# A change to a kernel

A Trainium2 kernel in raw Bass. Each change is traced through the code before it is run; then its result is given, and at the end why.

## The inputs

From the reference program:

~~~python
D_MODEL = 2048
BATCH = 1
SEQ = 512
DEPTH = 1
GLA_HEADS = 4
GLA_KEY_WIDTH = D_MODEL // 2
GLA_VAL_WIDTH = D_MODEL
GLA_DK = GLA_KEY_WIDTH // GLA_HEADS
GLA_DV = GLA_VAL_WIDTH // GLA_HEADS
GLA_GATE_RANK = 16
GLA_GATE_NORMALIZER = 16.0
GLA_CHUNK = 64
CONV_CHANNELS = D_MODEL
CONV_KERNEL = 31
PEER_HEADS = 8
PEER_N_KEYS = 128
PEER_N_EXPERTS = PEER_N_KEYS * PEER_N_KEYS
PEER_DKEY = 256
PEER_HALF = PEER_DKEY // 2
PEER_TOPK = 16
PEER_TOKEN_BLOCK = 128
EPS = 1e-6
IN_SIZES = (GLA_KEY_WIDTH, GLA_KEY_WIDTH, GLA_VAL_WIDTH, GLA_VAL_WIDTH,
            GLA_GATE_RANK, GLA_GATE_RANK, 2 * CONV_CHANNELS, D_MODEL, D_MODEL)
IN_WIDTH = 2 * GLA_KEY_WIDTH + 2 * GLA_VAL_WIDTH + 2 * GLA_GATE_RANK + 2 * CONV_CHANNELS + 2 * D_MODEL
kernel_name = "hybrid_gla_conformer_peer_encoder"
_drawn_inputs = setup_inputs
def setup_inputs(seed: int = 0) -> dict:
    key = jax.random.key(seed)
    ks = jax.random.split(key, 24)
    L, D = DEPTH, D_MODEL
    def nrm(k, shape, scale):
        return jax.random.normal(k, shape, jnp.float32) * scale
    return {
        "x": nrm(ks[0], (BATCH, SEQ, D), 1.0),
        "norm1_g": 1.0 + nrm(ks[1], (L, D), 0.02),
        "w_in": nrm(ks[2], (L, D, IN_WIDTH), D ** -0.5),
        "gla_gk_fwd_w": nrm(ks[3], (L, GLA_GATE_RANK, GLA_KEY_WIDTH), GLA_GATE_RANK ** -0.5),
        "gla_gk_fwd_b": nrm(ks[4], (L, GLA_KEY_WIDTH), 0.1),
        "gla_gk_bwd_w": nrm(ks[5], (L, GLA_GATE_RANK, GLA_KEY_WIDTH), GLA_GATE_RANK ** -0.5),
        "gla_gk_bwd_b": nrm(ks[6], (L, GLA_KEY_WIDTH), 0.1),
        "gla_onorm_g": 1.0 + nrm(ks[7], (L, GLA_HEADS, GLA_DV), 0.02),
        "gla_w_o": nrm(ks[8], (L, GLA_VAL_WIDTH, D), GLA_VAL_WIDTH ** -0.5),
        "conv_w": nrm(ks[9], (L, CONV_KERNEL, CONV_CHANNELS), CONV_KERNEL ** -0.5),
        "conv_b": nrm(ks[10], (L, CONV_CHANNELS), 0.01),
        "conv_ln_g": 1.0 + nrm(ks[11], (L, CONV_CHANNELS), 0.02),
        "conv_ln_b": nrm(ks[12], (L, CONV_CHANNELS), 0.01),
        "conv_w_pw2": nrm(ks[13], (L, CONV_CHANNELS, D), CONV_CHANNELS ** -0.5),
        "w_out": nrm(ks[14], (L, D, D), D ** -0.5),
        "norm2_g": 1.0 + nrm(ks[15], (L, D), 0.02),
        "peer_w_q": nrm(ks[16], (L, D, PEER_HEADS * PEER_DKEY), D ** -0.5),
        "peer_keys": nrm(ks[17], (L, PEER_HEADS, 2, PEER_N_KEYS, PEER_HALF), PEER_HALF ** -0.5),
        "peer_u": nrm(ks[18], (L, PEER_N_EXPERTS, D), D ** -0.5),
        "peer_v": nrm(ks[19], (L, PEER_N_EXPERTS, D), PEER_HEADS ** -0.5),
        "final_norm_g": 1.0 + nrm(ks[20], (D,), 0.02),
    }
def setup_inputs(seed=0):
    import zlib
    import numpy as np
    out = dict(_drawn_inputs(seed))
    spreads = {}
    factors = {'gla_gk_fwd_b': 3.084,
     'gla_gk_bwd_b': 3.06,
     'gla_onorm_g': 46.358,
     'conv_b': 4.042,
     'conv_ln_g': 40.974,
     'conv_ln_b': 80.518,
     'final_norm_g': 23.715,
     'norm2_g': 15.858}
    for name, (base, spread) in spreads.items():
        noise = np.random.default_rng([zlib.crc32(name.encode()), seed]).standard_normal(out[name].shape)
        drawn = base * np.exp(spread * noise) if base else spread * noise
        out[name] = __import__('jax').numpy.asarray(drawn.astype(out[name].dtype))
    for name, factor in factors.items():
        out[name] = (out[name] * factor).astype(out[name].dtype)
    return out
~~~

## The kernel

This version passes the check below. Parts that the changes do not touch are left out, as marked.

~~~python
import concourse.bass as bass
from concourse import mybir
from contextlib import ExitStack
import numpy as np
P = 128
F32 = mybir.dt.float32
U32 = mybir.dt.uint32
I32 = mybir.dt.int32
ALU = mybir.AluOpType
ACT = mybir.ActivationFunctionType
AX = mybir.AxisListType
D = 2048
T = 512
KT = D // P
NB = T // P
# ... lines 16 to 23 left out
PH = 8
NK = 128
TOP = 16
# ... lines 27 to 64 left out
SIDE = 3 * PH
STEPS = 2 * PH * TOP
SLOTS = 4
# ... lines 68 to 97 left out
class Chain:
    def __init__(self, eng, sem):
        self.eng, self.sem, self.n = eng, sem, 0
# ... lines 101 to 111 left out
    def step(self, ins):
        self.mark(ins)
        self.wait()
# ... lines 115 to 117 left out
def hybrid_block(nc, x, x_t, col_rows, w_in, w_v, w_ga, w_gb, w_gk, gk_f_w, gk_b_w, onorm_g, w_o, w_oq, w_pw2, w_pwq, w_out, norm2_g, w_q,
# ... lines 119 to 122 left out
    with ctx:
        def sb(name, shape, dt=F32):
            return ctx.enter_context(nc.sbuf_tensor(name, shape, dt))
        def sem(name):
            return ctx.enter_context(nc.semaphore(name))
        def view(t, off, *shape):
            n = 1
            for s in shape:
                n *= s
            a = t[:, off:off + n]
            if len(shape) == 2:
                a = a.rearrange("p (a b) -> p a b", b=shape[1])
            elif len(shape) == 3:
                a = a.rearrange("p (a b c) -> p a b c", b=shape[1], c=shape[2])
            return a
        arena_h = sb("arena_h", [P, KT * T])
        arena_o = sb("arena_o", [P, KT * T])
        YB = KT * T
        YB = KT * T
        RU, MG = YB, YB + 2 * SLOTS * D
        SG = MG + 4096
        arena_c = sb("arena_c", [P, SG + 1932])
# ... lines 145 to 148 left out
        small = sb("small", [P, 64])
# ... lines 150 to 156 left out
        x2 = view(arena_o, 0, KT, T)
# ... lines 158 to 187 left out
        gbc_o = take(D)
# ... lines 189 to 210 left out
        sgb1 = view(arena_c, MG, KT, P)
        mgT1 = hT[:, :, 0:P]
        qh1 = view(arena_c, SG + 1596, 2, P)
        s_1 = view(arena_c, MG, 2, PH, NK)
        sigm2 = view(arena_c, SG + 1200, 2, T2)
        mgT2 = hT[:, :, 0:T2]
        h2T2 = view(arena_h, 2 * D, KT, T2)
        gbc2_2 = view(arena_h, D, D)
        junk2 = view(arena_h, 0, KT, P)
        qh2 = view(arena_c, SG + 1200, 2, T2)
        junk_h = hT[:, :, 0:P]
        s_2 = view(arena_c, MG, 2, NB2, NK)
        uv_row = [view(arena_c, RU + s * 2 * D, 2 * D) for s in range(SLOTS)]
# ... lines 224 to 227 left out
        gbc2 = view(arena_c, MG, D)
        keysT = view(arena_c, MG + 2048, 2 * PH, NK)
        qh0 = view(arena_c, MG, 2, P)
# ... lines 231 to 246 left out
        work_00, end = topk_work(MG + 1280, 1, cand=view(arena_c, MG + 768, TOP * TOP),
                                 cand2=view(arena_c, MG + 1024, TOP * TOP),
                                 onehot=view(arena_c, MG + 1792, 1, TOP, TOP))
        assert end <= MG + 1792
        REST = PH - 1
# ... lines 252 to 255 left out
        half = REST * TOP
        work_0 = dict(vals=spare(0, 0, 2 * REST, TOP), s_rep=(spare(1, 0, NK), spare(1, NK, NK)),
                      best=spare(2, 0, REST, TOP), pa=spare(2, half, REST, TOP), pb=spare(3, 0, REST, TOP),
                      ia=spare(3, half, REST, TOP), ib=spare(4, 0, REST, TOP), ee=spare(4, half, REST, TOP),
                      idxf=spare(5, 0, 2 * REST, TOP), es=spare(5, 2 * half, REST),
                      idx_u=spare(6, 0, 2 * REST, TOP).bitcast(U32), pos_u=spare(7, 0, REST, TOP).bitcast(U32),
                      pos_a=spare(7, half, REST, TOP).bitcast(U32),
                      pos_b=view(arena_c, MG + 256, REST, TOP).bitcast(U32),
                      cand=work_00["cand"], cand2=work_00["cand2"],
                      onehot=cv[:, 0:REST, 2 * P:4 * P].rearrange("p h (a b) -> p h a b", b=TOP))
        work_1, end = topk_work(SG, 1, cand=view(arena_c, SG + 600, TOP * TOP),
                                cand2=view(arena_c, SG + 856, TOP * TOP),
                                onehot=view(arena_c, SG + 856, 1, TOP, TOP))
        assert end <= SG + 600
        work_2, end = topk_work(SG, NB2, cand=view(arena_c, MG + 512, TOP * TOP),
                                cand2=view(arena_c, MG + 768, TOP * TOP),
                                onehot=view(arena_c, MG + 1024, NB2, TOP, TOP))
        assert end <= SG + 1200
        diag1 = cols[:].rearrange("p k r -> p (k r)")[:, 0:SLOTS * P].rearrange("p (s f) -> p s f", f=P)
        HAD = 16 * STEPS // SLOTS
        def slot_of(n):
            return uv_row[n % SLOTS]
        def landed(n):
            return uv_ready[n % SLOTS], 16 * (n // SLOTS + 1)
        idx_cur2 = view(arena_c, SG + 1760, 2, TOP).bitcast(U32)
        diag = view(arena_h, 2 * D, SLOTS, P)
        act_u2 = view(arena_h, 2 * D + 512, 2, TOP)
# ... lines 283 to 290 stand in the diff
        x_in = [sem(f"x_in{b}") for b in range(NB)]
        cols_in = sem("cols_in")
        small_in = sem("small_in")
        gkw_in = sem("gkw_in")
        gbc_in = sem("gbc_in")
        wgk_in = sem("wgk_in")
        wgk_gain = sem("wgk_gain")
# ... lines 298 to 375 left out
        uv_ready = [sem(f"uv_ready{s}") for s in range(SLOTS)]
        dotted2 = sem("dotted2")
        uv_used = sem("uv_used")
        act2_done = sem("act2_done")
        diag_ready = sem("diag_ready")
        fin_bank = sem("fin_bank")
        fin_part = sem("fin_part")
        fin_sum = sem("fin_sum")
# ... lines 384 to 389 stand in the diff
        out_d = out[0].rearrange("(b p) d -> b p d", p=P)
        def block_of(a, b):
            return a[:, :, bass.ds(b * P, P)]
        def by_tile(a):
            return a.rearrange("p (k j) -> p k j", j=P)
        def slot_all(n):
            return wring[:, (n % RING) * TILE:(n % RING + 1) * TILE]
# ... lines 397 to 409 left out
        def _(sp):
            sp.dma_start(cols[:], col_rows).then_inc(cols_in, 16)
            sp.dma_start(wgk, w_gk).then_inc(wgk_in, 16)
            for c in range(4):
                sp.dma_start(hT[:, 4 * c:4 * c + 4, :], x_t[:, 4 * c:4 * c + 4, :]).then_inc(x_in[c], 16)
            def load(n, i, per, src):
                hold(sp, w_used, i * per + (n + 1), sp_passed)
                sp.dma_start(slot_all(n), src).then_inc(w_in_slot[n % RING], 16)
# ... lines 418 to 420 left out
            with sp.Fori(0, HEADS) as h:
# ... lines 422 to 424 left out
            def pair_loads(first, w_gate, o_gate, w_val, o_val):
                with sp.Fori(0, KT // 2) as i:
                    loads(first, i, 4, w_gate, i * 2 + o_gate, 2)
                    loads(first + 2, i, 4, w_val, i * 2 + o_val, 2)
            def row_loads(first, w, o):
                with sp.Fori(0, KT // 4) as i:
# ... lines 431 to 433 left out
            def group_loads(first, w_gate, w_val):
                with sp.Fori(0, KT // 4) as i:
# ... lines 436 to 443 left out
            with sp.Fori(0, 4) as j:
# ... lines 445 to 447 left out
            with sp.Fori(0, 3) as j:
# ... lines 449 to 456 left out
            row_loads(SB_GB1, w_in, WGB)
            row_loads(SB_PW1, w_pw2, 0)
            row_loads(SB_OUT1, w_out, 0)
            row_loads(SB_WQ1, w_q, 0)
            pair_loads(SB_MA2, w_in, WGA, w_o, 0)
            pair_loads(SB_MB2, w_in, WGB, w_pw2, 0)
            row_loads(SB_OUT2, w_out, 0)
# ... lines 464 to 474 stand in the diff
            G = nc.gpsimd
            G.memset(ident[:], 0.0).then_inc(const_step, 1)
            pool.wait_ge(const_step, 1)
            G.affine_select(out=ident[:], in_=ident[:], compare_op=ALU.not_equal, fill=1.0, base=0,
                            pattern=[[-1, P]], channel_multiplier=1).then_inc(consts, 1)
            G.memset(ones_d, 1.0 / D).then_inc(consts, 1)
            G.memset(later, 1.0).then_inc(const_step, 1)
# ... lines 482 to 500 left out
            def pair_gathers(idx_sem, idx, idx_first, first):
                with pool.Fori(0, PH // 2) as i:
                    for m in range(2):
                        hold(pool, idx_sem, i * 2 + (idx_first + m + 1), pool_passed)
                        for k in range(TOP):
                            n = m * TOP + k
                            at = bass.IndirectOffsetOnAxis(ap=idx[:, m, k:k + 1], axis=0)
                            hold(pool, uv_used, i * 2 * TOP + (first + n + 1), pool_passed)
                            s = n % SLOTS
                            pool.indirect_dma_start(out=uv_row[s], out_offset=None, in_=uv_tab, in_offset=at)\
# ... lines 511 to 514 left out
        def _(act):
            A = nc.scalar.activation
            for c in range(4):
                act.wait_ge(x_in[c], 16)
                A(sq_x[:, 4 * c:4 * c + 2, :], hT[:, 4 * c:4 * c + 2, :], ACT.Square).then_inc(n1_sq, 1)
            act.wait_ge(n1_ms, 1)
            A(rstd_x, rstd_x, ACT.Sqrt).then_inc(n1_root, 1)
            act.dma_start(gbc_o, onorm_g.rearrange("a h e -> a (h e)").broadcast_to([P, D])).then_inc(gbc_in, 16)
            with act.Fori(0, HEADS) as h:
                act.dma_start(gkw[0:RANK, :], gk_f_w[0][:, bass.ds(h * DK, DK)]).then_inc(gkw_in, 16)
                act.dma_start(gkw[32:32 + RANK, :], gk_b_w[0][:, bass.ds(h * DK, DK)]).then_inc(gkw_in, 16)
                for n in range(4):
                    act.wait_ge(q_mm, h * 4 + (n + 1))
                    dst = qT[:, n, :] if n < 2 else kT[:, n - 2, :]
                    A(dst, ps[n][:], ACT.Copy, scale=DK ** -0.5 if n < 2 else 1.0).then_inc(q_ev, 1)
                for u in range(4):
# ... lines 531 to 535 left out
                    A(t_abs, t_abs, ACT.Exp, scale=-1.0).then_inc(z_exp, 1)
# ... lines 537 to 539 left out
                    A(t_e, t_d, ACT.Exp, scale=1.0 / 16 if fwd else -1.0 / 16).then_inc(z_dec, 1)
                    A(dec[:, u, 0:3], dif[:, 0:3], ACT.Exp, scale=1.0 / 16).then_inc(z_dec, 1)
                    act.wait_ge(z_dec, h * 12 + (3 * u + 2))
                    A(t_d, t_d, ACT.Exp, scale=-1.0 / 16 if fwd else 1.0 / 16).then_inc(z_dec, 1)
                    act.wait_ge(z_qk, h * 4 + (u + 1))
                for b in range(NB):
                    act.wait_ge(v_mm, h * 4 + (b + 1))
                    A(v_tok[:, b, :], ps[b][:], ACT.Copy).then_inc(v_ev, 1)
                for j in range(NB):
                    act.wait_ge(sc_mm, h * 4 + (j + 1))
                    A(pair_w[:, j, :], ps[4 + j][:], ACT.Copy).then_inc(sc_ev, 1)
                def ot_out(c):
                    act.wait_ge(ot_tr, h * 4 + (c + 1))
                    A(oT[:, bass.ds(h * 4, 4), c * P:c * P + P],
                      ps[6 + c % 2][:].rearrange("p (m t) -> p m t", t=P), ACT.Copy).then_inc(ot_ev, 1)
                for c in range(NB):
# ... lines 556 to 558 left out
                    A(t_abs, o_bank(c)[:], ACT.Square, accum_out=small[:, 16 + c:17 + c]).then_inc(o_sum, 1)
                    act.wait_ge(o_ms, h * 4 + (c + 1))
                    A(small[:, 24 + c:25 + c], small[:, 20 + c:21 + c], ACT.Sqrt).then_inc(o_root, 1)
# ... lines 562 to 574 left out
            act.dma_start(gbc2, norm2_g.broadcast_to([P, D])).then_inc(gbc_in, 16)
# ... lines 576 to 586 left out
            for g in range(4):
                act.wait_ge(ln0["xc"], g + 1)
                A(sq0[:, 4 * g:4 * g + 4, :], cv[:, 4 * g:4 * g + 4, 0:P], ACT.Square).then_inc(ln0["sq"], 1)
            group_gate0(0)
            act.wait_ge(ln0["ms"], 1)
            A(root0, rstd0, ACT.Sqrt).then_inc(ln0["root"], 1)
            def ln_out(ln, t, lo, hi):
                A(cv[:, t, lo:hi], cv[:, t, lo:hi], ACT.Silu, bias=cols[:, t, R_LB:R_LB + 1],
                  scale=cols[:, t, R_LG:R_LG + 1]).then_inc(ln["act"], 1)
# ... lines 596 to 601 left out
            act.dma_start(block_of(x2, 0), by_tile(x_d[0])).then_inc(x_in[0], 16)
            for n in range(4, 8):
                group_gate0(n)
            for g in range(4):
                act.wait_ge(mg0_tr, g + 1)
                A(mgT0[:, 4 * g:4 * g + 4, :], by_tile(ps[2 + g][:]), ACT.Copy).then_inc(mg0_ev, 1)
            def norm2_sum(b, sq):
                A(sq, block_of(x2, b), ACT.Square, accum_out=small[:, 32 + b:33 + b]).then_inc(n2_sum, 1)
            def norm2_root(b):
                act.wait_ge(n2_ms, b + 1)
                A(small[:, 40 + b:41 + b], small[:, 36 + b:37 + b], ACT.Sqrt).then_inc(n2_root, 1)
            def norm2_out(b):
                for g in range(4):
# ... lines 615 to 617 left out
                    A(dst[:, 4 * g:4 * g + 4, :],
                      ps[n % 8][:].rearrange("p (k t) -> p k t", t=P), ACT.Copy).then_inc(n2_ev, 1)
            def queries_out(hg, m, nb, qh):
                for c in range(2):
                    act.wait_ge(pq_mm, hg * 2 + (c + 1))
                    A(qh[:, c, 0:nb * P], ps[4 * m + c][:, 0:nb * P], ACT.Copy).then_inc(pq_ev, 1)
            def scores_out(hg, m, nb, scores, scale=1.0):
                for c in range(2):
                    act.wait_ge(s_mm, hg * 2 + (c + 1))
                    A(scores(c), ps[4 * m + 2 + c][:, 0:nb * NK].rearrange("p (b n) -> p b n", n=NK),
                      ACT.Copy, scale=scale).then_inc(s_ev, 1)
# ... lines 629 to 634 left out
            def expert(U, k, dots=dotted, ahead=0):
# ... lines 636 to 639 left out
                A(act_w[:, one], act_g[:, one], ACT.Copy, scale=gate_all[:, bass.ds(U, 1), k]).then_inc(w_ready, 1)
# ... lines 641 to 657 left out
            def first_taps(j):
                act.wait_ge(pair["glu1"]["use"], 2 * j + 4)
                for m in range(2):
                    t = 2 * j + m
                    A(cv[:, t, P:T], upad1[:, m, 0:T1], ACT.Identity, bias=cols[:, t, R_CB:R_CB + 1],
                      scale=cols[:, t, R_CW:R_CW + 1]).then_inc(tap1, 1)
# ... lines 664 to 682 left out
            def beside(s):
# ... lines 684 to 693 left out
                if s == X1_AT:
                    act.wait_ge(pair["ma1"]["use"], 2 + 8)
                    act.dma_start(block_of(x2, 1), by_tile(x_d[1])).then_inc(x_in[1], 16)
                if 0 <= s - GB_AT < 4:
                    mb1_gates(s - GB_AT)
                if 0 <= s - SQUARE_AT < 4:
                    for t in range(4 * (s - SQUARE_AT), 4 * (s - SQUARE_AT) + 4):
# ... lines 701 to 703 left out
                        A(sqr1[:, t % 2, :], cv[:, t, P:T], ACT.Square).then_inc(ln1["sq"], 1)
                if 0 <= s - (SQUARE_AT + 1) < 4:
                    mb1_gates(4 + s - (SQUARE_AT + 1))
                if s == ROOT_AT:
                    act.wait_ge(ln1["ms"], 1)
                    A(rstd1, rstd1, ACT.Sqrt).then_inc(ln1["root"], 1)
# ... lines 710 to 717 left out
                if s == PW_AT + 9:
                    act.wait_ge(pair["mb1"]["use"], 2 + 8)
                    act.dma_start(gbc2, norm2_g.broadcast_to([P, D])).then_inc(gbc_in, 16)
# ... lines 721 to 736 left out
                if s == X2_AT:
                    act.wait_ge(pair["m2"]["use"], 2 + 8)
                    for b in range(2, NB):
                        act.dma_start(block_of(x2, b), by_tile(x_d[b])).then_inc(x_in[b], 16)
                if s == NORM2_AT:
                    act.wait_ge(out2["free"], 4 + 8)
                    act.dma_start(gbc2_2, norm2_g.broadcast_to([P, D])).then_inc(gbc_in, 16)
# ... lines 744 to 758 left out
            for s in range(2, STEPS):
                if s >= len(EARLY):
                    expert(s // TOP, s % TOP)
                if s >= SUMS_FROM:
# ... lines 763 to 765 left out
                    A(diag1[:, s % SLOTS, :], ident[:], ACT.Copy, scale=act_w[:, k:k + 1]).then_inc(diag1_ready, 1)
                beside(s)
            def unit_on_diag(U, after):
                for k in range(TOP):
                    expert(U, k, dotted2, -STEPS)
                    act.wait_ge(w_ready, U * TOP + (k + 1))
                    act.wait_ge(uv_used, U * TOP + (k + 1 - STEPS))
                    A(diag1[:, k % SLOTS, :], ident[:], ACT.Copy, scale=act_w[:, k:k + 1]).then_inc(diag1_ready, 1)
# ... lines 774 to 786 left out
            def final_sums(blocks):
                for b in blocks:
                    A(sq_f, block_of(x2, b), ACT.Square, accum_out=small[:, 48 + b:49 + b]).then_inc(fin_sum, 1)
                    act.wait_ge(fin_sum, b + 1)
            def final_roots(blocks):
                for b in blocks:
                    act.wait_ge(fin_ms, b + 1)
                    A(small[:, 56 + b:57 + b], small[:, 52 + b:53 + b], ACT.Sqrt).then_inc(fin_root, 1)
            def two_units(i, after):
                for n in range(2 * TOP):
                    m, k = n // TOP, n % TOP
                    one = slice(k, k + 1)
                    act.wait_ge(dotted2, i * 2 * TOP + (PH * TOP + n + 1))
                    A(act_g2[:, m, one], act_u2[:, m, one], ACT.Gelu).then_inc(act2_done, 1)
                    act.wait_ge(act2_done, i * 4 * TOP + (2 * n + 1))
                    A(act_w2[:, m, one], act_g2[:, m, one], ACT.Copy,
                      scale=gate_all[:, bass.ds(i * 2 + (SIDE + m), 1), k]).then_inc(act2_done, 1)
                    act.wait_ge(act2_done, i * 4 * TOP + (2 * n + 2))
                    act.wait_ge(uv_used, i * 2 * TOP + (PH * TOP + n + 1))
                    A(diag[:, n % SLOTS, :], ident[:], ACT.Copy, scale=act_w2[:, m, one]).then_inc(diag_ready, 1)
# ... lines 807 to 812 left out
                    if n == ROOTS_AT:
                        final_roots(blocks)
                return after
            def gains_load():
                act.wait_ge(mix1_free, 2)
                act.dma_start(gbc_f, final_g.rearrange("(a d) -> a d", a=1).broadcast_to([P, D])).then_inc(gbc_in, 16)
            two_units(0, norm_beside([0, 1], gains_load))
# ... lines 820 to 830 stand in the diff
            chain = Chain(dve, dve_chain)
            def mean_square(dst, src, n):
                return V.tensor_scalar(small[:, dst:dst + 1], small[:, src:src + 1], 1.0 / n, EPS, ALU.mult, ALU.add)
            def inverse(dst, src):
                return V.reciprocal(small[:, dst:dst + 1], small[:, src:src + 1])
            for p in pair.values():
                dve.sem_inc(p["use"], 2)
# ... lines 838 to 841 left out
            dve.sem_inc(row_used, SLOTS)
            dve.wait_ge(cols_in, 16)
            dve.wait_ge(wgk_in, 16)
            V.tensor_tensor(wgk, wgk, cols[:, :, R_N1:R_N1 + 1].broadcast_to([P, KT, 32 + RANK]), ALU.mult)\
                .then_inc(wgk_gain, 1)
            for c in range(4):
                mine = sq_x[:, 4 * c + 2:4 * c + 4, :]
                dve.wait_ge(x_in[c], 16)
                chain.step(V.tensor_tensor(mine, hT[:, 4 * c + 2:4 * c + 4, :], hT[:, 4 * c + 2:4 * c + 4, :], ALU.mult))
                dve.wait_ge(n1_sq, c + 1)
                V.tensor_tensor(sq_x[:, 4 * c:4 * c + 2, :], sq_x[:, 4 * c:4 * c + 2, :], mine, ALU.add)\
                    .then_inc(n1_sum, 1)
            dve.wait_ge(n1_mm, 1)
            V.tensor_scalar(rstd_x, ps[0][:], EPS, None, ALU.add).then_inc(n1_ms, 1)
            dve.wait_ge(n1_root, 1)
            chain.step(V.reciprocal(rstd_x, rstd_x))
            for k in range(KT):
                if k % 4 == 0:
                    dve.wait_ge(glow_mm, k // 4 + 1)
                V.scalar_tensor_tensor(hT[:, k, :], hT[:, k, :], cols[:, k, R_N1:R_N1 + 1], rstd_x,
                                       ALU.mult, ALU.mult).then_inc(n1_done, 1)
            for d in range(2):
                rank = slice(32 * d, 32 * d + RANK)
                V.tensor_tensor(glow[rank, :], ps[6][rank, :], rstd_x[rank, :], ALU.mult).then_inc(glow_done, 1)
            dve.wait_ge(consts, 5)
            dve.wait_ge(gbc_in, 16)
            with dve.Fori(0, HEADS) as h:
                chain.enter()
                for u in range(4):
# ... lines 871 to 873 left out
                    chain.step(V.tensor_scalar(t_l, ps[4 + u][:], bias, 0.0, ALU.add, ALU.min))
                    dve.wait_ge(z_ln, h * 4 + (u + 1))
                    chain.step(V.tensor_tensor(t_l, t_l, t_abs, ALU.subtract))
                    chain.step(V.tensor_tensor_scan(t_b, reset, t_l, 0.0, ALU.mult, ALU.add))
                    b3 = t_b.rearrange("p (c t) -> p c t", t=P)
                    src = b3
                    if d:
                        chain.step(V.tensor_tensor(t_l, t_b, t_l, ALU.subtract))
                        src = t_l.rearrange("p (c t) -> p c t", t=P)
                    ref = src[:, :, REF]
                    chain.mark(V.tensor_tensor(t_d.rearrange("p (c t) -> p c t", t=P), src,
                                               src[:, :, REF:REF + 1].broadcast_to([P, NB, P]), ALU.subtract))
                    chain.step(V.tensor_tensor(dif, b3[:, :, P - 1], ref, ALU.subtract))
                    chain.step(V.tensor_tensor(dif[:, 0:3], dif[:, 0:3], src[:, 1:4, REF], ALU.add))
# ... lines 888 to 894 left out
                    chain.mark(V.tensor_tensor(q_all, qT[:, m, :].rearrange("p (c t) -> p c t", t=P),
                                               t_e.rearrange("p (c t) -> p c t", t=P), ALU.mult))
                    chain.wait()
                    V.tensor_tensor(km[:, d, m, :], kT[:, m, :], t_d, ALU.mult).then_inc(z_qk, 1)
                    for lag in (1, 2, 3):
                        n = NB - lag
                        if d == 0:
                            far = reached(m, lag, n)
                            near = reached(m, NB + lag, n)
                            step = dec[:, u, 0:n]
                        else:
                            far = reached(m, NB * lag, n)
                            near = q_all[:, 0:n, :] if lag == 1 else reached(m, NB * (lag - 1), n)
                            step = dec[:, u, lag - 1:3]
                        ins = V.tensor_tensor(far, near, step.unsqueeze(2).broadcast_to([P, n, P]), ALU.mult)
                        if lag < 3:
                            chain.step(ins)
# ... lines 912 to 917 left out
                for c in range(NB):
# ... lines 919 to 921 left out
                    chain.step(inverse(28 + c, 24 + c))
                    if c >= 2:
                        dve.wait_ge(ot_tr, h * 4 + (c - 1))
                    V.scalar_tensor_tensor(on[:, c % 2, :], o_bank(c)[:], small[:, 28 + c:29 + c],
                                           gbc_o[:, bass.ds(h * DV, DV)], ALU.mult, ALU.mult).then_inc(o_norm, 1)
# ... lines 927 to 929 left out
            chain.step(V.memset(upad0, 0.0))
            p = pair["glu0"]
            with dve.Fori(0, KT // 4) as i:
                chain.enter()
                for m in range(2):
                    dve.wait_ge(p["val"], i * 2 + (m + 1))
                    dve.wait_ge(p["sig"], i * 2 + (m + 1))
                    V.tensor_tensor(upad0[:, :, PAD:PAD + GL], by_two(5 + 2 * m, GL), sig0[:, m], ALU.mult)\
# ... lines 938 to 941 left out
                    for r in range(TAPS):
                        for t in range(2):
# ... lines 944 to 946 left out
                            if r == 0:
                                ins = V.tensor_scalar(dst, upad0[:, t, 0:P], tap, cols[:, bass.ds(tile, 1), R_CB],
                                                      ALU.mult, ALU.add)
                            else:
                                chain.wait(but=1)
                                ins = V.scalar_tensor_tensor(dst, upad0[:, t, r:r + P], tap, dst, ALU.mult, ALU.add)
# ... lines 953 to 959 left out
            def og0_scale(n):
                dve.wait_ge(og0["sig"], n + 1)
                dst = oT[:, 2 * n:2 * n + 2, 0:P]
                V.tensor_tensor(dst, by_two(n, P), dst, ALU.mult).then_inc(og0["used"], 1)
            def add_tiles(first):
# ... lines 965 to 967 left out
                V.tensor_tensor(sq0[:, 0, :], sq0[:, 0, :], sq0[:, 1, :], ALU.add).then_inc(ln0["added"], 1)
            def merge0(n):
# ... lines 970 to 975 left out
                if n >= 4:
                    V.tensor_tensor(mg0[:, n - 4, :], tmp0, mg0[:, n - 4, :], ALU.add).then_inc(mg0_done, 1)
# ... lines 978 to 990 left out
            V.tensor_scalar(rstd0, ps[1][:, 0:P], EPS, None, ALU.add).then_inc(ln0["ms"], 1)
# ... lines 992 to 1001 left out
            for g in range(4):
                dve.wait_ge(out0["mm"], g + 1)
                dst = x2[:, 4 * g:4 * g + 4, 0:P]
                V.tensor_tensor(dst, by_tile(ps[g % 2][:]), dst, ALU.add).then_inc(out0["free"], 1)
# ... lines 1006 to 1009 left out
            def norm2_mean(b):
                dve.wait_ge(n2_sum, b + 1)
                mean_square(36 + b, 32 + b, D).then_inc(n2_ms, 1)
            def norm2(b, gain):
                dve.wait_ge(n2_root, b + 1)
                chain.step(inverse(44 + b, 40 + b))
                V.scalar_tensor_tensor(block_of(h2, b), block_of(x2, b), small[:, 44 + b:45 + b],
                                       gain, ALU.mult, ALU.mult).then_inc(n2_h, 1)
# ... lines 1018 to 1036 left out
            def topk_parts(first, count, nb, scores, w, place_in):
# ... lines 1038 to 1078 left out
                def part(f, *a):
# ... lines 1080 to 1101 left out
            def dot(n):
# ... lines 1103 to 1105 left out
                V.scalar_tensor_tensor(row, row, 1.0, block_of(h2, n // P), ALU.mult, ALU.mult,
                                       accum_out=act_u[:, n % TOP:n % TOP + 1]).then_inc(dotted, 1)
            def add_row(n):
                b, k = n // P, n % TOP
                dve.wait_ge(w_ready, n + 1)
                dve.wait_ge(row_used, n + SLOTS)
                V.scalar_tensor_tensor(block_of(x2, b), by_tile(slot_of(n)[:, D:2 * D]),
                                       act_w[:, k:k + 1], block_of(x2, b), ALU.mult, ALU.add).then_inc(row_used, 1)
# ... lines 1114 to 1125 left out
            def conv1(j, first, end):
                for n in range(first, end):
# ... lines 1128 to 1134 left out
                    ins = V.scalar_tensor_tensor(dst, upad1[:, m, r:r + T1], tap, dst, ALU.mult, ALU.add)
# ... lines 1136 to 1152 left out
            def mb1_merge(n):
# ... lines 1154 to 1163 left out
                V.tensor_tensor(dst, tmp1, dst, ALU.add).then_inc(mg1_done, 1)
            def merge2(n):
# ... lines 1166 to 1170 left out
                if n < 8:
                    V.tensor_tensor(dst, val, sigm2, ALU.mult).then_inc(p["use"], 1)
                else:
                    chain.step(V.tensor_tensor(sigm2, val, sigm2, ALU.mult))
                    V.tensor_tensor(dst, sigm2, dst, ALU.add).then_inc(p["use"], 1)
            def beside(s):
# ... lines 1177 to 1191 left out
                if s == RSTD_AT:
                    dve.wait_ge(ln1["sq_used"], KT)
                    V.tensor_scalar(rstd1, ps[1][:, 0:T1], EPS, None, ALU.add).then_inc(ln1["ms"], 1)
# ... lines 1195 to 1203 left out
                if 0 <= s - SCALE2_AT < 4:
                    for g in range(2 * (s - SCALE2_AT), 2 * (s - SCALE2_AT) + 2):
                        dst = cv[:, 2 * g:2 * g + 2, 2 * P:T]
                        V.tensor_tensor(dst, dst, rstd1[:, P:T1].unsqueeze(1).broadcast_to([P, 2, T2]), ALU.mult)\
# ... lines 1208 to 1210 left out
                if s in RES1_AT:
# ... lines 1212 to 1215 left out
                    dst = x2[:, 4 * g:4 * g + 4, P:2 * P]
                    V.tensor_tensor(dst, by_tile(ps[4 + g % 2][:]), dst, ALU.add).then_inc(out1["free"], 1)
                if s == NORM1_AT + 1:
                    norm2_mean(1)
                if s == NORM1_AT + 2:
                    dve.wait_ge(gbc_in, 48)
                    norm2(1, by_tile(gbc2))
                if 0 <= s - M2_AT < 16 * M2_EVERY and (s - M2_AT) % M2_EVERY == 0:
                    merge2((s - M2_AT) // M2_EVERY)
                if s in RES2_AT:
# ... lines 1226 to 1229 left out
                    for b in range(2):
                        dve.wait_ge(out2["mm"], 2 * g + b + 1)
                        dst = x2[:, 4 * g:4 * g + 4, (2 + b) * P:(3 + b) * P]
                        V.tensor_tensor(dst, by_tile(ps[2 * (g % 2) + b][:]), dst, ALU.add).then_inc(out2["free"], 1)
# ... lines 1234 to 1236 left out
                if NORM2_AT + 2 <= s < NORM2_AT + 4:
                    dve.wait_ge(gbc_in, 64)
                    norm2(s - NORM2_AT, by_tile(gbc2_2))
# ... lines 1240 to 1256 left out
            chain.step(V.memset(upad1[:, :, PAD + T1:], 0.0))
# ... lines 1258 to 1278 left out
            def add_sums(b, bank, free):
                for q in range(4):
                    dst = x2[:, 4 * q:4 * q + 4, b * P:b * P + P]
                    ins = V.tensor_tensor(dst, by_tile(ps[bank + q][:]), dst, ALU.add)
                ins.then_inc(free, 1)
            def close_block1():
                dve.wait_ge(uv_used, SLOTS)
                add_sums(1, 4, mix1_free)
                dve.wait_ge(mix1_free, 1)
            def close_block2():
                dve.wait_ge(uv_used, PH * TOP + SLOTS)
                for q in range(4):
                    ins = V.tensor_copy(x2[:, 4 * q:4 * q + 4, 2 * P:3 * P], by_tile(ps[4 + q][:]))
                ins.then_inc(mix1_free, 1)
                dve.wait_ge(mix1_free, 2)
            def unit(U, b, after):
                for k in range(TOP):
                    s = k % SLOTS
                    dve.wait_ge(uv_ready[s], (U - 2 * PH) * (16 * TOP // SLOTS) + (HAD + 16 * (k // SLOTS + 1)))
                    row = by_tile(uv_row[s][:, 0:D])
                    V.scalar_tensor_tensor(row, row, 1.0, block_of(h2, b), ALU.mult, ALU.mult,
                                           accum_out=act_u[:, k:k + 1]).then_inc(dotted2, 1)
# ... lines 1301 to 1322 left out
                    V.tensor_copy(idx_cur2[:, 0, :], idx_all[:, SIDE, :]).then_inc(idx2_ready, 1)
            unit(SIDE - 1, 2, hand_over)
            def final_means(blocks):
                for b in blocks:
                    dve.wait_ge(fin_sum, b + 1)
                    mean_square(52 + b, 48 + b, D).then_inc(fin_ms, 1)
            def final_scale(blocks):
# ... lines 1330 to 1336 stand in the diff
                    m, k = n // TOP, n % TOP
                    s = n % SLOTS
                    dve.wait_ge(uv_ready[s], (lu + PH) * (16 * TOP // SLOTS) + (HAD + 16 * (n // SLOTS + 1)))
                    row = by_tile(uv_row[s][:, 0:D])
                    V.scalar_tensor_tensor(row, row, 1.0, block_of(h2, b), ALU.mult, ALU.mult,
                                           accum_out=act_u2[:, m, k:k + 1]).then_inc(dotted2, 1)
                    if k == TOP // 2:
                        dve.wait_ge(uv_used, lu * TOP + (PH * TOP + m * TOP + SLOTS))
# ... lines 1345 to 1351 left out
                    if n == SUMS_AT + 1:
                        final_means(blocks)
                    if n == SCALE_AT:
                        dve.wait_ge(gbc_in, 80)
                        final_scale(blocks)
                return after
            two_units(NB - 1, 0, norm_beside([0, 1]), True)
# ... lines 1359 to 1373 stand in the diff
            def transposes(banks_first, n_banks, src, done, ready):
                for g in range(n_banks):
                    ready(g)
                    for q in range(4):
                        last = nc.tensor.transpose(ps[(banks_first + g) % 8][:, q * P:q * P + P],
                                                   src(4 * g + q), ident[:])
                    last.then_inc(done, 1)
# ... lines 1381 to 1415 left out
            def scores(h, j):
                def part(bank, lo, hi, d, moving):
# ... lines 1418 to 1421 left out
                part(4 + j, j * P, T, 0, lambda m: reach_flat(m, NB * j + j, NB - j))
                if j:
                    part(4 + j, 0, j * P, 1, lambda m: reach_flat(m, NB * j, j))
                pe.wait_ge(v_ev, h * 4 + (j + 1))
                part(j, 0, P, 1, lambda m: q_back[:, m, j * P:j * P + P]).then_inc(sc_mm, 1)
# ... lines 1427 to 1434 left out
            for h in range(HEADS):
# ... lines 1436 to 1444 left out
                for u in range(4):
                    rank = slice(32 * (u // 2), 32 * (u // 2) + RANK)
# ... lines 1447 to 1682 left out
            pe.wait_ge(row_used, SUMS_FROM + SLOTS)
            for s in range(SUMS_FROM, STEPS):
                pe.wait_ge(diag1_ready, s - SUMS_FROM + 1)
                for q in range(4):
                    last = M(ps[4 + q][:], diag1[:, s % SLOTS, :], slot_of(s)[:, D + q * 512:D + q * 512 + 512],
                             start=s == SUMS_FROM, stop=s == STEPS - 1)
                last.then_inc(uv_used if s >= STEPS - SLOTS else row_used, 1)
# ... lines 1690 to 1692 left out
                if 0 <= first < 2 * KT:
                    for step in range(first, first + QUERY_STEP):
                        c, kk = step // KT, step % KT
# ... lines 1696 to 1705 left out
            def residual(b, bank):
                for q in range(4):
                    M(ps[bank + q][:], ident[:], x2[:, 4 * q:4 * q + 4, b * P:b * P + P], start=True, stop=False)
            def products(i, heads):
                for m in range(2):
                    for k in range(TOP):
                        n = m * TOP + k
                        pe.wait_ge(diag1_ready, i * 2 * TOP + (STEPS - SUMS_FROM + n + 1))
                        for q in range(4):
                            last = M(ps[4 + q][:], diag1[:, k % SLOTS, :], uv_row[k % SLOTS][:, D + q * 512:D + q * 512 + 512],
                                     start=False, stop=not heads and n == 2 * TOP - 1)
                        last.then_inc(uv_used, 1)
# ... lines 1718 to 1720 left out
                        if 0 <= first < 2 * KT:
                            for step in range(first, first + QUERY_STEP):
                                c, kk = step // KT, step % KT
# ... lines 1724 to 1732 left out
                            head_scores(i * 2 + (2 * PH + 2 + m), 0, NB2, qh2)
            pe.wait_ge(mix1_free, 1)
            residual(2, 4)
            with pe.Fori(0, (PH - 2) // 2) as i:
                products(i, True)
            products((PH - 2) // 2, False)
            def last_products(i, ends):
# ... lines 1740 to 1748 stand in the diff
                        last.then_inc(uv_used, 1)
            pe.wait_ge(s_ev, 2 * 3 * PH)
            residual(3, 0)
            with pe.Fori(0, (UNITS - SIDE) // 2 - 1) as i:
                last_products(i, False)
            last_products((UNITS - SIDE) // 2 - 1, True)
_INS = ["x", "x_t", "col_rows", "w_in", "w_v", "w_ga", "w_gb", "w_gk", "gla_gk_fwd_w", "gla_gk_bwd_w", "gla_onorm_g",
# ... lines 1756 to 1762 left out
def laid_out(inputs):
# ... lines 1764 to 1767 left out
    ga = OGK + 2 * RANK + 2 * D
    out["w_ga"] = in_quarters(w_in[:, ga:ga + D])
    out["w_gb"] = in_quarters(w_in[:, ga + D:])
# ... lines 1771 to 1785 left out
def kernel(**inputs):
# ... lines 1787 to 1797 left out
    out = nc.dram_tensor("out_0", (1, T, D), mb.dt.float32, kind="ExternalOutput").ap()
# ... lines 1799 to 1801 left out
~~~

## The check

Each version is built for the chip and then run in the instruction-level simulator with its race detector on. The run must end, and the outputs must be finite and agree with the reference within bounds. A version can fail by a data race, a semaphore race, a deadlock, NaN or inf, wrong values, a read of memory that it has not written, or a refusal by the build. The simulator fills memory that was never written with NaN and refuses most reads of bytes that still belong to an earlier tile. The race detector takes semaphore waits and drains, with what follows from them, as order. Queue order serves between TensorE's matmuls and transposes, except in the row-tile case below; on another engine it does not order a compute instruction's write after an earlier compute instruction's read, whatever the distance. It also counts as data races, when nothing orders them, two engines on one PSUM bank and 32-partition quadrant, reads included; two matmuls from different row tiles of one tiling mode into one bank and quadrant; and two Pool instructions in which different Q7 cores both read or both write the same 16 partitions, the cores being counted from each operand's start partition. A wait on an engine's compute instruction covers its earlier compute instructions. Most reads of SBUF or PSUM bytes last written under another tensor's name are refused, padding included.

## Change 1, to the kernel above

~~~diff
--- before.py
+++ after.py
@@ -283,8 +283,10 @@
         act_g2 = view(arena_h, 2 * D + 544, 2, TOP)
         act_w2 = view(arena_h, 2 * D + 576, 2, TOP)
         gbc_f = view(arena_h, 3 * D, D)
+        y_ready = [view(arena_h, D, D), view(arena_c, MG, D), view(arena_h, D, D)]
         sq_f = view(arena_c, MG + 2048, KT, P)
         y_last = view(arena_h, 0, D)
+        sum_last = view(arena_h, 2 * D + D // 2, D // 2)
         ps = [ctx.enter_context(nc.psum_tensor(f"bank{n}", [P, 512], F32)) for n in range(8)]
         const_step = sem("const_step")
         consts = sem("consts")
@@ -384,6 +386,9 @@
         fin_ms = sem("fin_ms")
         fin_root = sem("fin_root")
         fin_y = sem("fin_y")
+        fin_y_act = sem("fin_y_act")
+        fin_last = sem("fin_last")
+        fin_gain = sem("fin_gain")
         out_done = sem("out_done")
         block = ctx.enter_context(nc.Block())
         x_d = x[0].rearrange("(b p) d -> b p d", p=P)
@@ -464,11 +469,13 @@
             row_loads(SB_WQ2, w_q, 0)
             for b in range(NB - 1):
                 sp.wait_ge(fin_y, b + 1)
-                sp.dma_start(by_tile(out_d[b]), block_of(x2, b)).then_inc(out_done, 16)
-            for half in range(2):
-                part = slice(half * (D // 2), (half + 1) * (D // 2))
-                sp.wait_ge(fin_y, NB + 1 + 2 * half)
-                sp.dma_start(out_d[NB - 1][:, part], y_last[:, part]).then_inc(out_done, 16)
+                sp.dma_start(out_d[b], y_ready[b]).then_inc(out_done, 16)
+            def last_half(half):
+                return slice(half * (D // 2), (half + 1) * (D // 2))
+            sp.wait_ge(fin_y, NB)
+            sp.dma_start(out_d[NB - 1][:, last_half(0)], y_last[:, last_half(0)]).then_inc(out_done, 16)
+            sp.wait_ge(fin_y_act, 2)
+            sp.dma_start(out_d[NB - 1][:, last_half(1)], y_last[:, last_half(1)]).then_inc(out_done, 16)
             sp.wait_ge(out_done, 16 * (NB + 1))
         @block.gpsimd
         def _(pool):
@@ -820,11 +827,22 @@
             two_units(1, norm_beside([2], lambda: None))
             with act.Fori(2, PH // 2) as i:
                 two_units(i, lambda n: None)
-            for q in range(4):
+            A(small[:, 12:13], small[:, 52:53], ACT.Sqrt)
+            def part_square(q, src):
+                A(view(arena_c, MG + 2048 + 512 * q, 512), src, ACT.Square, accum_out=small[:, 8 + q:9 + q])\
+                    .then_inc(fin_part, 1)
+            for q in (2, 3):
+                act.wait_ge(fin_last, q - 1)
+                part_square(q, sum_last[:, (q - 2) * 512:(q - 1) * 512])
+            for q in range(2):
                 act.wait_ge(fin_bank, q + 1)
-                A(view(arena_c, MG + 2048 + 512 * q, 512), ps[q][:], ACT.Square, accum_out=small[:, 8 + q:9 + q])\
-                    .then_inc(fin_part, 1)
+                part_square(q, ps[q][:])
             final_roots([NB - 1])
+            act.wait_ge(fin_gain, 4)
+            act.wait_ge(fin_ms, NB + 1)
+            for q in (2, 3):
+                part = slice(q * 512, (q + 1) * 512)
+                A(y_last[:, part], y_last[:, part], ACT.Copy, scale=small[:, 63:64]).then_inc(fin_y_act, 1)
         @block.vector
         def _(dve):
             V = nc.vector
@@ -1330,7 +1348,9 @@
                 for b in blocks:
                     dve.wait_ge(fin_root, b + 1)
                     chain.step(inverse(60 + b, 56 + b))
-                    V.scalar_tensor_tensor(block_of(x2, b), block_of(x2, b), small[:, 60 + b:61 + b],
+                    if b == 2:
+                        dve.wait_ge(out_done, 32)
+                    V.scalar_tensor_tensor(by_tile(y_ready[b]), block_of(x2, b), small[:, 60 + b:61 + b],
                                            by_tile(gbc_f), ALU.mult, ALU.mult).then_inc(fin_y, 1)
             def two_units(b, lu, after, first=False):
                 for n in range(2 * TOP):
@@ -1359,15 +1379,31 @@
             two_units(NB - 1, 2, norm_beside([2]))
             with dve.Fori(2, PH // 2) as j:
                 two_units(NB - 1, j * 2, lambda n: None)
+            dve.wait_ge(uv_used, SLOTS + 2 * PH * TOP - 1)
+            dve.wait_ge(act2_done, 2 * PH * TOP)
+            for q in (2, 3):
+                part = slice(q * 512, (q + 1) * 512)
+                V.scalar_tensor_tensor(sum_last[:, (q - 2) * 512:(q - 1) * 512], uv_row[SLOTS - 1][:, D + q * 512:D + q * 512 + 512],
+                                       act_w2[:, 1, TOP - 1:TOP], ps[q][:], ALU.mult, ALU.add).then_inc(fin_last, 1)
+            for q in (2, 3):
+                part = slice(q * 512, (q + 1) * 512)
+                dve.wait_ge(fin_last, q - 1)
+                V.tensor_tensor(y_last[:, part], sum_last[:, (q - 2) * 512:(q - 1) * 512], gbc_f[:, part], ALU.mult)\
+                    .then_inc(fin_gain, 1)
+            def gain_of(q):
+                part = slice(q * 512, (q + 1) * 512)
+                dve.wait_ge(fin_part, q + 3)
+                V.tensor_tensor(y_last[:, part], ps[q][:], gbc_f[:, part], ALU.mult).then_inc(fin_gain, 1)
+            gain_of(0)
             dve.wait_ge(fin_part, 4)
             chain.step(V.tensor_reduce(small[:, 51:52], small[:, 8:12], AX.X, ALU.add))
             mean_square(55, 51, D).then_inc(fin_ms, 1)
+            gain_of(1)
             dve.wait_ge(fin_root, NB)
-            chain.step(inverse(63, 59))
-            for q in range(4):
-                part = slice(q * 512, (q + 1) * 512)
-                V.scalar_tensor_tensor(y_last[:, part], ps[q][:], small[:, 63:64], gbc_f[:, part],
-                                       ALU.mult, ALU.mult).then_inc(fin_y, 1)
+            dve.wait_ge(fin_gain, 4)
+            inverse(63, 59).then_inc(fin_ms, 1)
+            dve.wait_ge(fin_ms, NB + 1)
+            V.tensor_scalar(y_last[:, 0:D // 2], y_last[:, 0:D // 2], small[:, 63:64], None, ALU.mult).then_inc(fin_y, 1)
         @block.tensor
         def _(pe):
             M = nc.tensor.matmul
@@ -1740,9 +1776,9 @@
                 for n in range(2 * TOP):
                     s, end = n % SLOTS, ends and n == 2 * TOP - 1
                     pe.wait_ge(diag_ready, i * 2 * TOP + (n + 1))
-                    for q in range(4):
+                    for q in range(2 if end else 4):
                         last = M(ps[q][:], diag[:, s, :], uv_row[s][:, D + q * 512:D + q * 512 + 512],
-                                 start=False, stop=end)
+                                 start=False, stop=end or (ends and n == 2 * TOP - 2 and q >= 2))
                         if end:
                             last.then_inc(fin_bank, 1)
                     if not end:
~~~

### Trace

1. Hunks in order.
- Views: `y_ready` uses arena_h [D, 2D), arena_c [MG, MG+2048), then arena_h [D, 2D) again; `sum_last` is arena_h [2D+1024, 2D+2048).
- Semaphores: `fin_y_act`, `fin_last` and `fin_gain` are new.
- SP: output DMAs read `y_ready[b]`; the last two wait on `fin_y` 4 and `fin_y_act` 2.
- ACT tail: a spare Sqrt into small[12], squares of `sum_last` (q 2, 3) and banks 0, 1, then a scaling Copy of y_last [1024, 2048).
- DVE `final_scale`: writes `y_ready[b]`, with an `out_done` 32 wait for b=2.
- DVE tail: adds the last expert row to banks 2 and 3 itself, multiplies by the gain, then scales the low half.
- PE: the last row goes to banks 0 and 1 only; `stop` for banks 2, 3 moves to n=30.

2. Does `y_ready` fit its buffers? In arena_h, `y_last` is [0, D), `diag` and the act_*2 views are [2D, 2D+608), `gbc_f` is [3D, 4D). So [D, 2D) touches none of them. Its earlier printed tenants include `gbc2_2` and strided `mgT1`/`mgT2`/`junk_h`. `gbc2_2` is read by DVE in `norm2(2)` and `norm2(3)`. Before `final_scale`, DVE waits on `fin_root`, which ACT raises after `dotted2` waits; that covers the earlier `norm2` reads. The `mgT2` reads by PE precede the `out2["mm"]` increments that DVE consumed.

3. In arena_c, [MG, MG+2048) held `s_2` (512 words), cand and cand2 (to MG+1024) and onehot (to MG+1536). The pairwise topk with NB2 covers blocks 2 and 3 together, and block 3's dots start after block 2's last unit. `sq_f` begins at MG+2048, exactly the end. ACT wrote `s_2` before DVE consumed it, and DVE's own reads are covered by the same `fin_root` round trip. Left-out lines might place something else here.

4. Is the reuse of [D, 2D) by b=2 ordered after DMA 0's read? `dve.wait_ge(out_done, 32)`: only DMAs 0 and 1 can have been issued, as DMA 2 needs `fin_y` 3, which this very instruction gives. 32 therefore means both complete. The DMA page of the Trainium skill says only the full increment proves a DMA done; here the sum of both full increments is required and no third can fill it. SP issues 0 on `fin_y` 1 and 1 on `fin_y` 2, neither depending on b=2, so nothing cycles.

5. Layout of the output: `by_tile(y_ready[b])` is [128, 16, 128], matching `block_of(x2, b)`, and flat [128, 2048] then matches `out_d[b]`. The feature order k*128+j is the same as before.

6. PE, last trip, i=3. n=30 (s=2): four matmuls, q=2 and 3 with stop, the last incrementing `uv_used`. n=31 (s=3): q=0 and 1, each with stop and `fin_bank`, giving 1 and 2. ACT waits for 1 and 2, so no missing bank 2/3 increments are awaited.

7. `uv_used` count: the STEPS loop gives 4 (s = 252..255). `products` runs three trips plus one at 32 each: 128. `last_products` has four trips: 128 less the unsignalled n=31, so 127. Total 259. The wait is SLOTS + 256 - 1 = 259, so it is met only by n=30 of the last trip. All four banks' earlier matmuls are covered, and a deadlock by one is excluded.

8. PSUM conflict while DVE reads banks 2 and 3? PE can then be writing only banks 0 and 1. ACT reads `sum_last` and later banks 0, 1. Different banks, which the PSUM page permits. DVE's instruction has one PSUM tensor input, `ps[q]`; the other is the SBUF row, so the one-PSUM-input rule holds.

9. Arithmetic of the replacement: row slot SLOTS-1 = 3 = 31 % 4; weight `act_w2[:, 1, 15]`, the value that scales `diag` for n=31. (row * w) + bank gives the omitted product. Weight readiness: each n adds two to `act2_done`; the last Copy brings 192+64 = 256, equal to `2 * PH * TOP`. The row's V half arrives with its U half, and DVE waited for `uv_ready[3]` before the n=31 dot. That dot writes only columns [0, D), and no gather follows. PE reads the same V half concurrently, only reads.

10. `sum_last` first write: the older `h2T2` held these bytes, read by PE for queries, all before `uv_used` 259. ACT wrote them before PE read. Every byte of both halves is written before `fin_last` 1 and 2; ACT waits q-1 = 1 then 2, and DVE waits the same numbers before its own multiply. Reads by ACT and DVE overlap harmlessly.

11. `fin_part` sequence: q=2 gives 1, q=3 gives 2, q=0 gives 3, q=1 gives 4. `gain_of(0)` waits 3, so ACT has left bank 0; ACT may be on bank 1 meanwhile. `gain_of(1)` waits 4. Neither bank is shared in time. PE's writes reach DVE through `fin_bank` and ACT. The reduction over small[8:12] waits 4, all columns present. ACT's scratch writes over `sq_f` follow `act.wait_ge(fin_sum, b + 1)`.

12. Is the spare Sqrt sound? small[52] was written by `mean_square(52, ...)`, and `final_roots` already waited on `fin_ms` 1. small[12] is outside the accumulators 8..11 and the 16.. columns; no printed read uses it. Some left-out line could, but the printed code gives no sign.

13. Normalisation handshake: `fin_ms` reaches 3 from blocks 0..2, 4 from `mean_square(55...)`, 5 from the inverse. ACT's root waits 4 and raises `fin_root` to 4; DVE waits 4, then `fin_gain` 4, then inverts. The `fin_gain` increments are two before and two from `gain_of`: exactly 4, all issued before the wait. ACT waits `fin_gain` 4 and `fin_ms` 5 before reading small[63] and the high half. No wait precedes its own producer.

14. The same-engine read of small[63] by the final `tensor_scalar`: the Vector page warns that its drain does not make this safe. `dve.wait_ge(fin_ms, NB + 1)` supplies the needed wait. The low half's gain writes are covered by `fin_gain` 4. In place, with no shift, DVE takes [0, 1024) and ACT [1024, 2048): disjoint.

15. Output counts: `fin_y` is 3+1 = 4 = NB; `fin_y_act` 2 after q=2 and 3. Five output DMAs give 80 = 16*(NB+1). Both halves of block 3 are gain times sum times inverse root, the same product reordered, so only rounding differs.

16. Weighing: no fault was found. The riskiest new access is the DVE read of banks 2 and 3 with the last gathered row while PE still works; `dve.wait_ge(uv_used, SLOTS + 2 * PH * TOP - 1)` closes it, with `act2_done` 256 beside it. What remains is an unseen tenant of arena_h [D, 2D) or small[12]. The forecast is a pass.

Verdict before the run: it passes the check (chance of passing: 90 in 100).

### Result

The version passed the check. It also gave the right result on a Trainium2 chip.

## Why change 1 passed

A near version deadlocked:

~~~text
DeadlockException: Deadlock detected!
simulate(): machine quiescent with 5 timeline(s) still parked — deadlock:
  The program has branches, so an instruction said to be still to come may never run.
  Core 0: SP is stuck at I-1212 (DMACopy, kernel.py:476): fin_y (Sem244) is 4 and must be >= 5. Everything found on this core that adds to it has run; DVE I-11849 (TensorScalarPtr, kernel.py:1406) is the last in program order.
  Core 0: PL is stuck at I-16735 (EventSemaphore): barrier_Pool_Activation_PE_DVE_SP_gather (Sem96) is 3 and must be >= 4. SP I-16732 (Drain, just after kernel.py:478) would add 1, but comes 3 instructions after I-1212, where SP is stuck.
[cut]
~~~

From that version to this one:

~~~diff
--- before.py
+++ after.py
@@ -473,5 +473,5 @@
             def last_half(half):
                 return slice(half * (D // 2), (half + 1) * (D // 2))
-            sp.wait_ge(fin_y, NB + 1)
+            sp.wait_ge(fin_y, NB)
             sp.dma_start(out_d[NB - 1][:, last_half(0)], y_last[:, last_half(0)]).then_inc(out_done, 16)
             sp.wait_ge(fin_y_act, 2)
~~~

The easiest place to break was the count of `fin_y`. In the old tail, four quarter-width instructions each raised it after the three blocks, so it ended at 7, and the old waits of `NB + 1 + 2 * half` (5 and 7) could be met.

Now `final_scale` raises it once each for blocks 0, 1 and 2. One `tensor_scalar` over `y_last[:, 0:D // 2]` raises it once more. The high half is signalled on `fin_y_act` instead. The total is 3 + 1 = 4 = NB, so `sp.wait_ge(fin_y, NB)` is met exactly when the low half is scaled.

The near version differs only in waiting for `NB + 1` = 5. Its message fits: SP is stuck at the DMACopy with `fin_y` 4 where 5 is required, and DVE I-11849, a TensorScalarPtr, is the last incrementer in program order. Pool's stuck barrier follows from SP.

The rule comes from the code's counts and the message: a wait above the sum of all increments never ends.

The other risky access is DVE reading banks 2 and 3 while PE finishes banks 0 and 1. PE raises `uv_used` to 4 + 128 + 127 = 259, which equals `SLOTS + 2 * PH * TOP - 1`. What happens without that wait is not run.

The trace in hindsight. The forecast was right. Step 15 decided it: it counts `fin_y` as 3 + 1 = 4 = NB, the total that the near version's wait exceeds. Step 7 (259), step 9 (256), step 11 (`fin_part` 4), step 13 (`fin_ms` 5, `fin_gain` 4) and the 80 of `out_done` all recount correctly. 

Step 16 ranks the `uv_used` access as riskiest; the near version shows the `fin_y` count to be at least as exposed. Steps 3 and 12 rested partly on left-out lines, for other tenants of arena_c from MG and for `small[12]`, and step 16 repeats the doubt for arena_h [D, 2D). The pass settles these for the simulator; the chip run shows a right result as well.

To carry over. When a change merges several signalling instructions into one or moves part of them to another engine's semaphore, total every remaining increment of the old semaphore and compare it with each wait's constant, including the waits on the engine that stores the output.
